# A change to a kernel

A Trainium2 kernel in Tile for eight cores. Each change is traced through the code before it is run; then its result is given, and at the end why.

## The inputs

From the reference program:

~~~python
D_MODEL = 1024
BATCH = 1
SEQ = 512
DEPTH = 1
N_MEM = 256
GRID_W = 64
HY_W = 512
NA_HEADS = 8
NA_HEAD_DIM = 64
NA_W = NA_HEADS * NA_HEAD_DIM
NA_WIN_ROWS = 8
NA_WIN_COLS = 16
SC_W = 512
XA_HEADS = 4
XA_HEAD_DIM = D_MODEL // XA_HEADS
D_FF = 2816
HY_ORDER = 2
HY_EMB = 33
HY_HIDDEN = 64
HY_FAST_DECAY = 0.3
HY_SLOW_DECAY = 1.5
HY_TARGET = 1e-2
N_BRANCH = 3
EPS = 1e-6
PROJ_W = 3 * HY_W + 3 * NA_W + 3 * SC_W + N_BRANCH * D_MODEL
kernel_name = "hybrid_hyena_natten_shortconv_encoder"
_drawn_inputs = setup_float32
def setup_float32(seed: int = 0) -> dict:
    key = jax.random.key(0)
    ks = jax.random.split(key, 24)
    def nrm(k, shape, scale):
        return jax.random.normal(k, shape, jnp.float32) * scale
    return {
        "x": nrm(ks[0], (BATCH, SEQ, D_MODEL), 1.0),
        "mem": nrm(ks[1], (BATCH, N_MEM, D_MODEL), 1.0),
        "norm_gains": 1.0 + nrm(ks[2], (DEPTH, 6, D_MODEL), 0.05),
        "mem_norm": 1.0 + nrm(ks[3], (DEPTH, D_MODEL), 0.05),
        "w_in": nrm(ks[4], (DEPTH, D_MODEL, PROJ_W), D_MODEL ** -0.5),
        "gate_bias": nrm(ks[5], (DEPTH, N_BRANCH, D_MODEL), 0.02),
        "hy_short_w": nrm(ks[6], (DEPTH, 3, 3 * HY_W), 3 ** -0.5),
        "hy_w1": nrm(ks[7], (DEPTH, HY_EMB, HY_HIDDEN), HY_EMB ** -0.5),
        "hy_b1": nrm(ks[8], (DEPTH, HY_HIDDEN), 0.02),
        "hy_w2": nrm(ks[9], (DEPTH, HY_HIDDEN, HY_HIDDEN), HY_HIDDEN ** -0.5),
        "hy_b2": nrm(ks[10], (DEPTH, HY_HIDDEN), 0.02),
        "hy_w3": nrm(ks[11], (DEPTH, HY_HIDDEN, 2 * HY_ORDER * HY_W), 0.05 * HY_HIDDEN ** -0.5),
        "hy_freq": 1.0 + nrm(ks[12], (DEPTH, 2, HY_HIDDEN), 0.05),
        "hy_bias": nrm(ks[13], (DEPTH, HY_ORDER, HY_W), 0.1),
        "na_rpb": nrm(ks[14], (DEPTH, NA_HEADS, 2 * NA_WIN_ROWS - 1, 2 * NA_WIN_COLS - 1), 0.02),
        "sc_conv_w": nrm(ks[15], (DEPTH, 3, SC_W), 3 ** -0.5),
        "w_branch": nrm(ks[16], (DEPTH, N_BRANCH, HY_W, D_MODEL), HY_W ** -0.5),
        "w_out": nrm(ks[17], (DEPTH, D_MODEL, D_MODEL), D_MODEL ** -0.5),
        "xa_wq": nrm(ks[18], (DEPTH, D_MODEL, D_MODEL), D_MODEL ** -0.5),
        "xa_wkv": nrm(ks[19], (DEPTH, D_MODEL, 2 * D_MODEL), D_MODEL ** -0.5),
        "xa_wo": nrm(ks[20], (DEPTH, D_MODEL, D_MODEL), D_MODEL ** -0.5),
        "ffn_up": nrm(ks[21], (DEPTH, D_MODEL, 2 * D_FF), D_MODEL ** -0.5),
        "ffn_conv": nrm(ks[22], (DEPTH, 3, 2 * D_FF), 3 ** -0.5),
        "ffn_down": nrm(ks[23], (DEPTH, D_FF, D_MODEL), D_FF ** -0.5),
    }
def setup_float32(seed=0):
    import zlib
    import numpy as np
    out = dict(_drawn_inputs(seed))
    spreads = {}
    factors = {'gate_bias': 8.0, 'hy_b1': 8.0, 'hy_b2': 8.0, 'hy_freq': 8.0, 'na_rpb': 26.761}
    for name, (base, spread) in spreads.items():
        noise = np.random.default_rng([zlib.crc32(name.encode()), seed]).standard_normal(out[name].shape)
        drawn = base * np.exp(spread * noise) if base else spread * noise
        out[name] = __import__('jax').numpy.asarray(drawn.astype(out[name].dtype))
    for name, factor in factors.items():
        out[name] = (out[name] * factor).astype(out[name].dtype)
    return out
def setup_inputs():
    return {k: jnp.asarray(v).astype(jnp.bfloat16) for k, v in setup_float32(0).items()}
~~~

## The kernel

This version passes the check below. Parts that the changes do not touch are left out, as marked.

~~~python
import math
import ml_dtypes
import numpy as np
import concourse.bass as bass
from concourse import mybir
BF = mybir.dt.bfloat16
F32 = mybir.dt.float32
ALU = mybir.AluOpType
ACT = mybir.ActivationFunctionType
AX = mybir.AxisListType
G = [list(range(8))]
EPS = 1e-6
MAGIC = 12582912.0
ALL = ("core_a", "core_b", "hbm")
PAIR = ("core_a", "core_b")
W0 = (0, 8, 24, 32)
def input_shard_spec():
    return {
        "gate_bias": (None, None, ALL),
        "hy_bias": (None, None, ALL),
        "na_rpb": (None, ALL, None, None),
        "sc_conv_w": (None, None, ALL),
        "xa_wq": (None, "hbm", PAIR),
        "xa_wo": (None, PAIR, "hbm"),
        "ffn_down": (None, ALL, None),
    }
def _consts():
    i = np.arange(512)
    ang = np.pi * np.outer(2 * i + 1, 2 * i + 1) / 2048.0
    dft = np.stack([np.cos(ang), np.sin(ang)]).reshape(2, 4, 128, 512).transpose(2, 0, 1, 3)
    dft = np.ascontiguousarray(dft.reshape(128, 4096)).astype(ml_dtypes.bfloat16)
    w = np.pi * (2 * i + 1) / 1024.0
    cw = (np.cos(w / 2) / 512).reshape(4, 128).T
    sw = (np.sin(w / 2) / 512).reshape(4, 128).T
    fcst = np.ascontiguousarray(np.concatenate([cw, sw, -cw], 1)).astype(np.float32)
    f32 = np.float32
    t = np.linspace(0.0, 1.0, 512, dtype=f32)[:, None]
    ww = (2.0 * math.pi * np.arange(512, dtype=f32)[:, None] / 512).astype(f32)
    f = np.linspace(1e-4, 15, 16, dtype=f32)[None, :]
    z = np.concatenate([t, np.cos(f * ww), -np.sin(f * ww)], -1).astype(f32)
    zh = z.astype(ml_dtypes.bfloat16)
    zl = (z - zh.astype(f32)).astype(ml_dtypes.bfloat16)
    z66 = np.ascontiguousarray(np.concatenate([zh.T, zl.T], 1))
    deltas = np.abs(np.linspace(math.log(1e-2) / 1.5, math.log(1e-2) / 0.3, 512, dtype=f32))
    dec = np.exp(-t * deltas[None, :]).astype(f32)
    dec = np.ascontiguousarray(dec.reshape(4, 128, 8, 64).transpose(2, 1, 0, 3).reshape(8, 128, 256))
    ident = np.eye(128, dtype=f32)
    masks = np.zeros((3, 8, 16, 8, 32), f32)
    for n, ti in enumerate((0, 1, 3)):
        c = 16 * ti + np.arange(16)
        cs = np.clip(c - 8, 0, 48)
        kc = W0[ti] + np.arange(32)
        ok = (kc[None] >= cs[:, None]) & (kc[None] < cs[:, None] + 16)
        masks[n] = np.where(ok, 0.0, -1e30)[None, :, None, :]
    masks = masks.reshape(3, 128, 256)[:, ::-1].transpose(1, 0, 2).reshape(128, 768)
    cpk = np.ascontiguousarray(np.concatenate([ident, masks, ident[::-1]], 1)).astype(ml_dtypes.bfloat16)
    return dft, fcst, z66, dec, cpk
def kernel(tc, ins, outs):
    nc = tc.nc
    V, S, T, P, SY = nc.vector, nc.scalar, nc.tensor, nc.gpsimd, nc.sync
    dft_d, fc_d, z_d, dec_d, cpk_d = _consts()
    dft_d = nc.inline_tensor(dft_d, name="c_dft")
    fc_d = nc.inline_tensor(fc_d, name="c_fc")
    z_d = nc.inline_tensor(z_d, name="c_z")
    dec_d = nc.inline_tensor(dec_d, name="c_dec")
    cpk_d = nc.inline_tensor(cpk_d, name="c_pk")
    scr2 = nc.dram_tensor("rpb_win", [3, 16, 480], BF)
    scr = nc.dram_tensor("rpb_pad", [15, 64], BF)
    pid = SY.partition_id()
    ds = bass.ds
    from contextlib import ExitStack
    with ExitStack() as es:
        main_pool = es.enter_context(tc.sbuf_pool(name="sb", bufs=1))
        wk2 = es.enter_context(tc.sbuf_pool(name="wk", bufs=2))
        es2 = ExitStack()
        pp = [
            es2.enter_context(tc.psum_pool(name="ps", bufs=4)),
            es2.enter_context(tc.psum_pool(name="tpp", bufs=4)),
        ]
        cur = [es2.enter_context(tc.sbuf_pool(name="early", bufs=1))]
        def sb(shape, dt=BF, name=None):
            return cur[0].tile(shape, dt, name=name)
        def msb(shape, dt=BF, name=None):
            return main_pool.tile(shape, dt, name=name)
        def mm():
            return pp[0].tile([128, 512], F32, name="mm")
        def tp():
            return pp[1].tile([128, 1024], BF, name="tp")
        x_sb = sb([128, 4, 1024], name="x_sb")
        xr = ins["x"][0].rearrange("(t p) n -> p t n", p=128)
        for t in range(4):
            S.dma_start(out=x_sb[:, t, :], in_=xr[:, t, :])
        dft = sb([128, 2, 4, 512], name="dft")
        dfr = dft_d[:, :].rearrange("p (a k f) -> p a k f", a=2, k=4)
        for a in range(2):
            S.dma_start(out=dft[:, a], in_=dfr[:, a])
        S.preload_act_table(ACT.Sqrt)
        w_in = ins["w_in"][0].rearrange("(k p) n -> p k n", p=128)
        def load_w(name, cols, width, off):
            w = sb([128, 8, len(cols) * width], name=name)
            for n, c in enumerate(cols):
                SY.dma_start(out=w[:, :, n * width : (n + 1) * width], in_=w_in[:, :, ds(off + c, width)])
            return w
        warmt = msb([128, 512], name="warmt")
        P.memset(warmt[:], 0)
        pad = sb([15, 64], name="pad")
# ... lines 107 to 111 left out
        SY.dma_start(out=ident_t[:], in_=cpk_d[:, 0:128])
        ident = ident_t[:]
        zt = sb([33, 2, 512], name="zt")
        SY.dma_start(out=zt[:], in_=z_d[:, :].rearrange("p (a t) -> p a t", a=2))
        w1s = sb([33, 64], name="w1s")
        SY.dma_start(out=w1s[:], in_=ins["hy_w1"][0])
        prf = sb([4, 2, 64], name="prf")
        for n, nm in ((0, "hy_b1"), (1, "hy_b2")):
            SY.dma_start(out=prf[n : n + 1], in_=ins[nm][:, :].unsqueeze(1).to_broadcast([1, 2, 64]))
        SY.dma_start(out=prf[2:4], in_=ins["hy_freq"][0].unsqueeze(1).to_broadcast([2, 2, 64]))
        prow = msb([54, 128], name="prow")
        V.memset(prow[:], 0)
        SY.dma_start(out=prow[0:48, :], in_=ins["norm_gains"][0].rearrange("a (k p) -> (a k) p", p=128))
        hs = ins["hy_short_w"][0].rearrange("a (g c) -> a g c", g=3)
        SY.dma_start(out=prow[48:51, :].rearrange("a (g c) -> a g c", g=2), in_=hs[:, 0:2, ds(o64, 64)])
        SY.dma_start(out=prow[51:54, 0:64], in_=hs[:, 2, ds(o64, 64)])
        wT0 = load_w("wT0", (0, 512), 64, o64)
        w2b = sb([128, 64], name="w2b")
        SY.dma_start(out=w2b[0:64, :], in_=ins["hy_w2"][0])
        SY.dma_start(out=w2b[64:128, :], in_=ins["hy_w2"][0])
        w3 = sb([128, 4, 64], name="w3")
        for hf in range(2):
            SY.dma_start(
# ... lines 135 to 137 left out
        SY.dma_start(out=dec[:], in_=dec_d[ds(pid, 1), :, :].rearrange("o p (t c) -> p (o t) c", t=4))
        wT1 = load_w("wT1", (1536, 2048), 64, o64)
        brow = sb([1, 128], name="brow")
        SY.dma_start(out=brow[:], in_=ins["hy_bias"][:, :, :].rearrange("o a c -> o (a c)"))
        fcst = sb([128, 12], F32, name="fcst")
        SY.dma_start(out=fcst[:], in_=fc_d[:, :])
        wnv = load_w("wnv", (2560,), 64, o64)
        mhalf = msb([128, 1], F32, name="mhalf")
        P.memset(mhalf[:], -0.5)
        epst = msb([128, 1], F32, name="epst")
        P.memset(epst[:], EPS)
        epst4 = msb([128, 1], F32, name="epst4")
        P.memset(epst4[:], 4 * EPS)
        nb = sb([128, 3, 256], name="nb")
        for n, ti in enumerate((0, 1, 3)):
            src = bass.AP(scr, W0[ti] - 16 * ti + 16, [[1, 16], [64, 15], [1, 32]])
            P.dma_start(out=scr2[n].rearrange("c (a b) -> c a b", a=15), in_=src)
        prow3 = msb([14, 128], name="prow3")
        P.memset(prow3[:], 0)
# ... lines 157 to 166 left out
        wT2 = load_w("wT2", (3584, 4096), 64, o64)
        mem = sb([128, 2, 1024], name="mem")
        SY.dma_start(out=mem[:], in_=ins["mem"][0].rearrange("(t p) n -> p t n", p=128))
        hd2 = nc.s_assert_within(pid >> 1, 0, 3) * 256
        wkv = ins["xa_wkv"][0].rearrange("(k p) n -> p k n", p=128)
        wk = sb([128, 8, 256], name="wk_sb")
        SY.dma_start(out=wk[:], in_=wkv[:, :, ds(hd2, 256)])
        wq = sb([128, 4, 256], name="wq_sb")
        SY.dma_start(out=wq[:], in_=ins["xa_wq"][0].rearrange("(k p) n -> p k n", p=128))
# ... lines 176 to 182 left out
        SY.dma_start(out=wv[:], in_=wkv[:, :, ds(hd2 + 1024, 256)])
        wo = sb([128, 2, 512], name="wo_sb")
        SY.dma_start(out=wo[:], in_=ins["xa_wo"][0].rearrange("(k p) n -> p k n", p=128))
# ... lines 186 to 200 left out
        for a in range(3):
            SY.dma_start(
                out=prow2[4 * a : 4 * a + 4, :],
                in_=fcv[a, :, ds(pid * 352, 256)].rearrange("g (j c) -> g j c", j=2),
            )
            SY.dma_start(out=prow2[12 + 2 * a : 14 + 2 * a, 0:96], in_=fcv[a, :, ds(pid * 352 + 256, 96)])
        wout = msb([128, 8, 1024], name="wout")
        SY.dma_start(out=wout[:], in_=ins["w_out"][0].rearrange("(a p) n -> p a n", p=128))
        mo = es.enter_context(tc.manual_schedule(engines={T.engine}))
        def warm(n):
            p_ = mm()
            for _ in range(n):
                T.matmul(p_[:], warmt[:, 0:128], warmt[:], start=True, stop=True)
        warm(8)
        def params(src, n):
            t_ = tp()
            T.transpose(t_[:, 0:n], src, ident[0:n, 0:n])
            g_ = msb([128, n], F32, name="gc%d" % n)
            V.tensor_copy(g_[:], t_[:, 0:n])
            return g_
        pf = params(prf[:].rearrange("p a c -> p (a c)"), 4)
        fq = sb([128, 2], F32, name="fq")
        V.tensor_scalar(fq[:], pf[:, 2:4], 1.0 / (2 * math.pi), None, op0=ALU.mult)
        bq = sb([128, 2], F32, name="bq")
        V.tensor_tensor(bq[:], pf[:, 0:2], fq[:], op=ALU.mult)
        def row_norm(src, nt, dst, tag, use_pool):
            ss = sb([128, nt], F32, name=tag + "ss")
            rs = sb([128, nt], F32, name=tag + "rs")
            for t in range(nt):
                c = slice(t, t + 1)
                junk = wk2.tile([128, 1024], BF, name="junk")
                if t % 2:
                    V.tensor_tensor_reduce(
                        junk[:], src[:, t, :], src[:, t, :], 1.0, 0.0, op0=ALU.mult, op1=ALU.add, accum_out=ss[:, c]
                    )
                else:
                    S.activation(junk[:], src[:, t, :], ACT.Square, accum_out=ss[:, c])
                if use_pool:
                    V.tensor_scalar(rs[:, c], ss[:, c], 1.0 / 1024, EPS, op0=ALU.mult, op1=ALU.add)
                    P.tensor_tensor(rs[:, c], rs[:, c], mhalf[:, 0:1], op=ALU.pow)
                else:
                    last = S.activation(rs[:, c], ss[:, c], ACT.Sqrt, scale=1.0 / 1024, bias=epst[:])
                    V.reciprocal(rs[:, c], rs[:, c])
                V.tensor_scalar(dst[:, t, :], src[:, t, :], rs[:, c], None, op0=ALU.mult)
            return None if use_pool else last
        def sin_layer(p_, col, dst):
            y = wk2.tile([128, 256], F32, name="fy")
            V.tensor_scalar(y[:], p_[:, 0:256], fq[:, col : col + 1], bq[:, col : col + 1], op0=ALU.mult, op1=ALU.add)
            n_ = wk2.tile([128, 256], F32, name="fn")
            V.tensor_scalar(n_[:], y[:], MAGIC, MAGIC, op0=ALU.add, op1=ALU.subtract)
            V.tensor_tensor(y[:], y[:], n_[:], op=ALU.subtract)
            return S.activation(dst[:], y[:], ACT.Sin, scale=6.283185)
        p2 = mm()
        for hf in range(2):
            for a in range(2):
                T.matmul(
                    p2[64 * hf : 64 * hf + 64, 0:256], w1s[:], zt[:, a, 256 * hf : 256 * hf + 256],
                    start=(a == 0), stop=(a == 1),
                )
        warm(12)
        xn = x_sb
        lastn = row_norm(x_sb, 4, xn, "x", False)
        with tc.issue_after(lastn.ins):
            S.preload_act_table(ACT.Sin)
        hT = sb([128, 8, 512], name="hT")
        h1 = sb([128, 256], F32, name="h1")
        sin_layer(p2, 0, h1)
        w2f = sb([128, 128], F32, name="w2f")
        V.memset(w2f[:], 0)
        for hf in range(2):
            q = slice(64 * hf, 64 * hf + 64)
            V.tensor_copy(w2f[q, q], w2b[q, :])
        gc = params(prow[:], 54)
        gc3 = params(prow3[:], 14)
        def gain(n):
            return gc[:, 8 * n : 8 * n + 8]
        gbh = msb([128, 3], F32, name="gbh")
        V.tensor_scalar(gbh[:], gc3[:, 8:11], 0.5, None, op0=ALU.mult)
        pairm = msb([128, 128], F32, name="pairm")
        for c in range(2):
            V.tensor_tensor(pairm[:, 64 * c : 64 * c + 64], ident[:, 0:64], ident[:, 64:128], op=ALU.add)
        hbank = [tp() for _ in range(4)]
        for t in range(4):
            for k in range(8):
                o = (k % 2) * 512 + t * 128
                T.transpose(hbank[k // 2][:, o : o + 128], xn[:, t, k * 128 : k * 128 + 128], ident)
        for k in range(8):
            src = hbank[k // 2][:, (k % 2) * 512 : (k % 2) * 512 + 512]
            if k // 2 % 2:
                S.activation(hT[:, k, :], src, ACT.Copy, scale=gc[:, k : k + 1])
            else:
                V.tensor_scalar(hT[:, k, :], src, gc[:, k : k + 1], None, op0=ALU.mult)
        p2 = mm()
        T.matmul(p2[:, 0:256], w2f[:], h1[:], start=True, stop=True)
        h2 = sb([128, 256], BF, name="h2")
        last_sin = sin_layer(p2, 1, h2)
        with tc.issue_after(last_sin.ins):
            S.preload_act_table(ACT.Exp)
        ysend = sb([128, 8, 3, 64], name="ysend")
        gsend = sb([128, 8, 3, 64], name="gsend")
        def ysl(p0, p1, b):
            return ysend[p0:p1, :, b, :]
        def proj(w, c0, c1):
            p_ = mm()
            for k in range(8):
                T.matmul(p_[0 : c1 - c0, :], w[:, k, c0:c1], hT[:, k, :], start=(k == 0), stop=(k == 7))
            return p_
        def conv3(dst, src, taps, m):
            S.activation(dst[0:m, :], src[0:m, :], ACT.Copy, scale=taps[1])
            V.scalar_tensor_tensor(dst[0:m, 1:512], src[0:m, 0:511], taps[0], dst[0:m, 1:512], op0=ALU.mult, op1=ALU.add)
            V.scalar_tensor_tensor(dst[0:m, 0:511], src[0:m, 1:512], taps[2], dst[0:m, 0:511], op0=ALU.mult, op1=ALU.add)
        diag = sb([128, 3, 128], name="diag")
        for a in range(3):
            V.tensor_scalar(diag[:, a, :], ident, gc[:, 48 + a : 49 + a], None, op0=ALU.mult)
        c0 = sb([128, 514], name="c0")
        V.memset(c0[:, 0:514:513], 0)
        pT0 = proj(wT0, 0, 128)
        S.activation(c0[:, 1:513], pT0[:], ACT.Copy)
        hd = sb([128, 4, 4, 64], F32, name="hd")
        for t2 in range(2):
            p_ = mm()
            q = slice(64 * t2, 64 * t2 + 64)
            for tt in range(2):
                T.matmul(
                    p_[:, tt * 256 : tt * 256 + 256], h2[q, tt * 128 : tt * 128 + 128],
                    w3[q].rearrange("p g c -> p (g c)"), start=True, stop=True,
                )
            for tt in range(2):
# ... lines 329 to 336 left out
        V.memset(hdv[0:1, 0, 1, :], 0)
        V.tensor_tensor(hdv[0:1, 0, 0, :], hdv[0:1, 0, 0, :], brow[:], op=ALU.add)
        pT1 = proj(wT1, 0, 128)
        qT = sb([64, 512], name="qT")
        kT = sb([64, 512], name="kT")
        S.activation(
            qT[:].rearrange("p (i r c) -> p i r c", i=4, r=8),
            pT1[0:64, :].rearrange("p (r i c) -> p i r c", r=8, i=4),
            ACT.Copy,
            scale=0.125,
        )
        S.activation(kT[:], pT1[64:128, :], ACT.Copy)
        pv0 = mm()
        for t in range(4):
            for a in range(3):
                T.matmul(
                    pv0[:, t * 128 : t * 128 + 128], c0[:, t * 128 + a : t * 128 + a + 128], diag[:, a, :],
                    start=(a == 0), stop=(a == 2),
                )
# ... lines 356 to 359 left out
        vw = sb([128, 8, 64], name="vw")
        pvw = mm()
        for k in range(8):
            for hf in range(2):
# ... lines 364 to 368 left out
        for i in range(4):
            (S.copy if i % 2 else V.tensor_copy)(
                vwT[:, i, :].rearrange("p (r c) -> p r c", r=4),
                pvw[:, 0:256].rearrange("p (r c) -> p r c", r=4)[:, :, W0[i] : W0[i] + 32],
            )
        hpm = sb([128, 4, 2, 128], name="hpm")
        V.tensor_tensor(hpm[:, :, 0, :], hdv[:, :, 0, :], hdv[:, :, 1, :], op=ALU.add)
        V.tensor_tensor(hpm[:, :, 1, :], hdv[:, :, 0, :], hdv[:, :, 1, :], op=ALU.subtract)
        kre = sb([128, 2, 4, 64], F32, name="kre")
        kim = sb([128, 2, 4, 64], F32, name="kim")
        for ft in range(4):
            p_ = mm()
            for cs in range(2):
                for k in range(4):
                    T.matmul(
                        p_[:, cs * 256 : cs * 256 + 256],
                        dft[:, cs, k, ft * 128 : ft * 128 + 128],
                        hpm[:, k].rearrange("p a c -> p (a c)"),
                        start=(k == 0),
# ... lines 388 to 390 left out
            ka = wk2.tile([128, 2, 2, 64], F32, name="ka")
            S.activation(ka[:, 0], pv[:, 0, 0], ACT.Copy, scale=fcst[:, ft : ft + 1])
            S.activation(ka[:, 1], pv[:, 1, 1], ACT.Copy, scale=fcst[:, 8 + ft : 9 + ft])
            V.scalar_tensor_tensor(kre[:, :, ft], pv[:, 1, 0], fcst[:, 4 + ft : 5 + ft], ka[:, 0], op0=ALU.mult, op1=ALU.add)
            V.scalar_tensor_tensor(kim[:, :, ft], pv[:, 0, 1], fcst[:, 4 + ft : 5 + ft], ka[:, 1], op0=ALU.mult, op1=ALU.add)
        def spectrum(rhs, o, yri):
            zz = [mm(), mm()]
            for cs in range(2):
                for ft in range(4):
                    for k in range(4):
                        T.matmul(
                            zz[cs][:, ft * 64 : ft * 64 + 64],
                            dft[:, cs, k, ft * 128 : ft * 128 + 128],
                            rhs(k),
                            start=(k == 0),
                            stop=(k == 3),
                        )
            kr = kre[:, o].rearrange("p f c -> p (f c)")
            ki = kim[:, o].rearrange("p f c -> p (f c)")
            za = wk2.tile([128, 2, 256], BF, name="za")
            zb = wk2.tile([128, 2, 256], BF, name="zb")
            V.tensor_tensor(za[:, 0], zz[0][:, 0:256], kr, op=ALU.mult)
            V.tensor_tensor(zb[:, 1], zz[0][:, 0:256], ki, op=ALU.mult)
            V.tensor_tensor(zb[:, 0], zz[1][:, 0:256], ki, op=ALU.mult)
            V.tensor_tensor(yri[:, 0], za[:, 0], zb[:, 0], op=ALU.add)
            V.tensor_tensor(za[:, 1], zz[1][:, 0:256], kr, op=ALU.mult)
            V.tensor_tensor(yri[:, 1], za[:, 1], zb[:, 1], op=ALU.subtract)
        yri = sb([128, 2, 256], name="yri")
        spectrum(lambda k: vx[:, k, 0:64], 0, yri)
        nbm = sb([128, 3, 256], name="nbm")
        P.tensor_tensor(nbm[:], nb[:], cpk[:, 0:768].rearrange("p (a b) -> p a b", a=3), op=ALU.add)
        k3 = kT[:].rearrange("p (r c) -> p r c", r=8)
        pr = sb([128, 4, 256], name="pr")
# ... lines 424 to 426 left out
        for i2 in range(2):
            p_ = mm()
            for ii in range(2):
                i = 2 * i2 + ii
                o = p_[:, ii * 256 : ii * 256 + 256]
                T.matmul(o, cpk[:, 768:896], nbm[:, (0, 1, 1, 2)[i], :], start=True, stop=False)
                T.matmul(
                    o, qT[:, 128 * i : 128 * i + 128], k3[:, :, W0[i] : W0[i] + 32], start=False, stop=True
                )
            V.tensor_reduce(
                nmx[:, 2 * i2 : 2 * i2 + 2], p_[:].rearrange("p (a b) -> p a b", a=2), axis=AX.X, op=ALU.max, negate=True
            )
            for ii in range(2):
                i = 2 * i2 + ii
                S.activation(
                    pr[:, i, :], p_[:, ii * 256 : ii * 256 + 256], ACT.Exp, bias=nmx[:, i : i + 1],
                    accum_out=psm[:, i : i + 1],
                )
        V.reciprocal(prc[:], psm[:])
        pT3 = proj(wT3, 0, 128)
        x2c = sb([64, 512], name="x2c")
        conv3(x2c, pT3, [gc[0:64, 51 + a : 52 + a] for a in range(3)], 64)
        bg = sb([64, 512], name="bg")
        S.activation(bg[:], pT3[64:128, :], ACT.Copy)
        zp = mm()
        for t in range(4):
            n_ = 0
            for cs in range(2):
                for ft in range(4):
                    T.matmul(
                        zp[:, t * 64 : t * 64 + 64],
                        dft[:, cs, ft, t * 128 : t * 128 + 128],
                        yri[:, cs, ft * 64 : ft * 64 + 64],
                        start=(n_ == 0),
                        stop=(n_ == 7),
                    )
                    n_ += 1
        z2 = sb([128, 4, 64], name="z2")
        V.tensor_tensor(z2[:], zp[:, 0:256].rearrange("p (t c) -> p t c", t=4), vx[:, :, 64:128], op=ALU.mult)
        pT2 = proj(wT2, 0, 128)
        xs = sb([64, 512], name="xs")
        S.activation(xs[:], pT2[64:128, :], ACT.Copy)
        cx = sb([64, 512], name="cx")
        V.tensor_tensor(cx[:], pT2[0:64, :], xs[:], op=ALU.mult)
        cc_ = sb([64, 512], name="cc_")
        conv3(cc_, cx, [gc3[0:64, 11 + a : 12 + a] for a in range(3)], 64)
        V.tensor_tensor(
            ysl(0, 64, 2), cc_[:].rearrange("p (s r) -> p s r", s=8), bg[:].rearrange("p (s r) -> p s r", s=8), op=ALU.mult
        )
        V.tensor_copy(ysl(64, 128, 2), ysl(0, 64, 2))
        yri2 = sb([128, 2, 256], name="yri2")
        spectrum(lambda k: z2[:, k, :], 1, yri2)
        t_ = tp()
        for i in range(4):
            T.transpose(t_[:, i * 128 : i * 128 + 128], vwT[:, i, :], ident)
        S.activation(vw[:], t_[:, 0:512].rearrange("p (a c) -> p a c", a=8), ACT.Copy)
        pt = sb([128, 8, 128], name="pt")
        t_ = tp()
        for i in range(4):
            V.tensor_scalar(pr[:, i, :], pr[:, i, :], prc[:, i : i + 1], None, op0=ALU.mult)
            for hf in range(2):
                T.transpose(t_[:, (2 * i + hf) * 128 : (2 * i + hf + 1) * 128], pr[:, i, hf * 128 : hf * 128 + 128], ident)
        S.activation(pt[:, 0:4], t_[:, 0:512].rearrange("p (a c) -> p a c", a=4), ACT.Copy)
        V.tensor_copy(pt[:, 4:8], t_[:, 512:1024].rearrange("p (a c) -> p a c", a=4))
        po = mm()
        for i in range(4):
            for hf in range(2):
                T.matmul(
                    po[0:64, i * 128 : i * 128 + 128], vw[:, 2 * i + hf, :], pt[:, 2 * i + hf, :],
                    start=(hf == 0), stop=(hf == 1),
                )
        for i in range(4):
            S.activation(
                ysend[0:64, :, 1, 16 * i : 16 * i + 16],
                po[0:64, i * 128 : i * 128 + 128].rearrange("p (r c) -> p r c", r=8),
                ACT.Copy,
            )
        V.tensor_copy(ysl(64, 128, 1), ysl(0, 64, 1))
        memn = mem
        row_norm(mem, 2, memn, "m", True)
        memT = sb([128, 8, 256], name="memT")
        for k4 in range(2):
            t_ = tp()
            for kk in range(4):
                for t in range(2):
                    k = 4 * k4 + kk
                    T.transpose(t_[:, kk * 256 + t * 128 : kk * 256 + t * 128 + 128], memn[:, t, k * 128 : k * 128 + 128], ident)
            for kk in range(4):
                k = 4 * k4 + kk
                V.tensor_scalar(memT[:, k, :], t_[:, kk * 256 : kk * 256 + 256], gc3[:, k : k + 1], None, op0=ALU.mult)
        py = mm()
        n_ = 0
        for cs in range(2):
            for ft in range(4):
                for hf in range(2):
                    T.matmul(
                        py[64 * hf : 64 * hf + 64, 0:256], yri2[:, cs, ft * 64 : ft * 64 + 64],
                        dft[:, cs, ft, 256 * hf : 256 * hf + 256], start=(n_ == 0), stop=(n_ == 7),
                    )
                n_ += 1
        for hf in range(2):
            V.tensor_tensor(
                ysend[0:64, 4 * hf : 4 * hf + 4, 0, :],
                py[64 * hf : 64 * hf + 64, 0:256].rearrange("p (s r) -> p s r", s=4),
                x2c[:, 256 * hf : 256 * hf + 256].rearrange("p (s r) -> p s r", s=4), op=ALU.mult,
            )
        V.tensor_copy(ysl(64, 128, 0), ysl(0, 64, 0))
        def exchange2(dsts, srcs, **kw):
            with tc.collective(replica_groups=G, shared_outs=dsts, sems=2) as cc:
                incs = [cc.remote_dma_broadcast_einops(d, x, remote_sem=r, **kw) for d, x, r in zip(dsts, srcs, cc.sems)]
                for d, r, inc in zip(dsts, cc.sems, incs):
                    cc.wait_inc(r, inc, acquire=[d])
        def exchange(dst, src, stream=None, **kw):
            with tc.collective(replica_groups=G, shared_outs=[dst], sems=1, stream=stream) as cc:
                (r,) = cc.sems
                inc = cc.remote_dma_broadcast_einops(dst, src, remote_sem=r, **kw)
                cc.wait_inc(r, inc, acquire=[dst])
        yrecv = msb([128, 8, 3, 64], name="yrecv")
# ... lines 545 to 548 left out
        kmT = sb([128, 2, 256], name="kmT")
        p_ = mm()
        for dt_ in range(2):
            for k in range(8):
                T.matmul(
                    p_[:, dt_ * 256 : dt_ * 256 + 256], wk[:, k, dt_ * 128 : dt_ * 128 + 128], memT[:, k, :],
                    start=(k == 0), stop=(k == 7),
                )
        S.activation(kmT[:], p_[:].rearrange("p (a c) -> p a c", a=2), ACT.Copy)
        wqT = sb([128, 2, 512], name="wqT")
        t_ = tp()
        for it in range(4):
            for dt_ in range(2):
                T.transpose(
                    t_[:, dt_ * 512 + it * 128 : dt_ * 512 + it * 128 + 128], wq[:, it, dt_ * 128 : dt_ * 128 + 128], ident
                )
        V.tensor_copy(wqT[:], t_[:].rearrange("p (a c) -> p a c", a=2))
        asend = sb([128, 4, 256], name="asend")
        g2h = sb([128, 4], F32, name="g2h")
        t_ = tp()
        T.transpose(t_[:, 0:4], g2r[:], ident[0:4, 0:4])
        V.tensor_scalar(g2h[:], t_[:, 0:4], 1.0 / 16, None, op0=ALU.mult)
        for i2 in range(2):
            p_ = mm()
            for ii in range(2):
                it = 2 * i2 + ii
# ... lines 575 to 579 left out
            for ii in range(2):
                it = 2 * i2 + ii
                V.tensor_scalar(asend[:, it, :], p_[:, ii * 256 : ii * 256 + 256], g2h[:, it : it + 1], None, op0=ALU.mult)
        vmT = sb([128, 2, 256], name="vmT")
        p_ = mm()
        for dt_ in range(2):
            for k in range(8):
                T.matmul(
                    p_[:, dt_ * 256 : dt_ * 256 + 256], wv[:, k, dt_ * 128 : dt_ * 128 + 128], memT[:, k, :],
                    start=(k == 0), stop=(k == 7),
                )
        S.activation(vmT[:], p_[:].rearrange("p (a c) -> p a c", a=2), ACT.Copy)
        usend = msb([128, 2, 512], name="usend")
        for mt in range(2):
            p_ = mm()
            for dt_ in range(2):
                T.matmul(p_[:], vmT[:, dt_, mt * 128 : mt * 128 + 128], wo[:, dt_, :], start=(dt_ == 0), stop=(dt_ == 1))
            S.activation(usend[:, mt, :], p_[:], ACT.Copy)
        for b in range(3):
            pg = proj(wG, 128 * b, 128 * b + 128)
            lasta = S.activation(
                gsend[:, :, b, :], pg[:].rearrange("p (s r) -> p s r", s=8), ACT.Tanh, bias=gbh[:, b : b + 1], scale=0.5
            )
        grecv = msb([128, 8, 3, 64], name="grecv")
        exchange(
            grecv[:].rearrange("p s b r -> p s (b r)"), gsend[:].rearrange("p s b r -> p s (b r)"),
            rearrange="R p S f -> S p R f",
        )
        a_all = msb([128, 8, 1024], name="a_all")
        exchange(a_all[:], asend[:].rearrange("p a b -> p (a b)"), repeat="R p f -> S p R f")
        with tc.issue_after(lasta.ins):
            S.preload_act_table(ACT.Sqrt)
        es2.close()
        pp[0] = es.enter_context(tc.psum_pool(name="ps2", bufs=7, reuse_waits="tile"))
        pp[1] = es.enter_context(tc.psum_pool(name="tpp2", bufs=1, reuse_waits="tile"))
        cur[0] = es.enter_context(tc.sbuf_pool(name="late", bufs=1, reuse_waits="tile"))
        wk3 = es.enter_context(tc.sbuf_pool(name="wk3", bufs=2, reuse_waits="tile"))
        u_all = sb([128, 8, 1024], name="u_all")
        exchange(u_all[:], usend[:].rearrange("p a b -> p (a b)"), repeat="R p f -> S p R f")
# ... lines 619 to 623 left out
        for b in range(3):
            p_ = mm()
            for j in range(8):
                for a in range(4):
# ... lines 628 to 632 left out
            V.scalar_tensor_tensor(
                u_[:], grecv[:, :, b, :], 1.0, p_[:].rearrange("p (k r) -> p k r", k=8), op0=ALU.add, op1=ALU.mult
            )
            us.append(u_)
        mg = sb([128, 8, 64], name="mg")
        V.tensor_tensor(mg[:], us[0][:], us[1][:], op=ALU.add)
        V.tensor_tensor(mg[:], mg[:], us[2][:], op=ALU.add)
        def halves_mm(terms):
            p_ = mm()
            n = len(terms)
            for i, (lhs, rhs) in enumerate(terms):
                for c in range(2):
                    T.matmul(p_[64 * c : 64 * c + 64, :], lhs, rhs(c), start=(i == 0), stop=(i == n - 1))
            return p_
        def rstd(ss, bias, name):
            p_ = mm()
            n = len(ss)
            for i, a in enumerate(ss):
                T.matmul(p_[:, 0:1], pairm[:], a, start=(i == 0), stop=(i == n - 1))
            rs = sb([128, 1], F32, name=name)
            rstd.last = S.activation(rs[:], p_[:, 0:1], ACT.Sqrt, scale=1.0 / 1024, bias=bias[:])
            V.reciprocal(rs[:], rs[:])
            return rs
        def sumsq(src, name):
            ss = sb([128, 1], F32, name=name)
            junk = wk3.tile([128, 512], BF, name="junk3")
            S.activation(junk[:], src, ACT.Square, accum_out=ss[:])
            return ss[:]
        def norm_residual(p_, bias, g, res, name):
            ss = sumsq(p_[:], name + "ss")
            og = sb([128, 512], F32, name=name + "og")
            V.tensor_tensor(og[:], p_[:], g, op=ALU.mult)
            rs = rstd([ss], bias, name + "rs")
            ob = sb([128, 512], name=name + "b")
            V.scalar_tensor_tensor(ob[:], og[:], rs[:], res, op0=ALU.mult, op1=ALU.add)
            of = sb([128, 512], F32, name=name + "f")
            V.scalar_tensor_tensor(of[:], og[:], rs[:], res, op0=ALU.mult, op1=ALU.add)
            return ob, of
# ... lines 671 to 685 left out
        t_ = tp()
# ... lines 687 to 713 left out
        t_ = tp()
# ... lines 715 to 762 left out
        JM = ((0, 128), (1, 128), (2, 96))
        ups = [(j, m, g, mm()) for j, m in JM for g in range(2)]
        def up_part(t, q):
            j, m, g, p_ = t
            for jj in range(2):
                for c in range(2):
                    T.matmul(
                        p_[0:m, :], wup[:, c * 4 + 2 * q + jj, g, 128 * j : 128 * j + m], halls[q][:, :, jj, c, :],
                        start=(q == 0 and jj == 0 and c == 0), stop=(q == 1 and jj == 1 and c == 1),
                    )
        for t in ups[:2]:
            up_part(t, 0)
        for i, t in enumerate(ups):
# ... lines 776 to 779 left out
            cv = wk3.tile([128, 512], BF, name="cv%d" % g)
            cols = [(4 * a + 2 * g + j) if j < 2 else (12 + 2 * a + g) for a in range(3)]
            conv3(cv, p_, [gf[0:m, c : c + 1] for c in cols], m)
            if g == 0:
                ge = wk3.tile([128, 512], BF, name="ge")
# ... lines 785 to 815 left out
        for hh in range(2):
# ... lines 817 to 820 left out
            junk = wk3.tile([128, 512], BF, name="junk3")
# ... lines 822 to 845 left out
~~~

## The check

Each version is built for the chip and then run in the instruction-level simulator with its race detector on. The run must end, and the outputs must be finite and agree with the reference within bounds. A version can fail by a data race, a semaphore race, a deadlock, NaN or inf, wrong values, a read of memory that it has not written, or a refusal by the build. The simulator fills memory that was never written with NaN and refuses most reads of bytes that still belong to an earlier tile. Tile gives a tile its slot at its first write; tiles of one tag take their slots in the order in which the code first writes them, while other ready work may be reordered; a deadlock over slots is found when the kernel is built.

## Change 1, to the kernel above

~~~diff
--- before.py
+++ after.py
@@ -90,11 +90,6 @@
         xr = ins["x"][0].rearrange("(t p) n -> p t n", p=128)
         for t in range(4):
             S.dma_start(out=x_sb[:, t, :], in_=xr[:, t, :])
-        dft = sb([128, 2, 4, 512], name="dft")
-        dfr = dft_d[:, :].rearrange("p (a k f) -> p a k f", a=2, k=4)
-        for a in range(2):
-            S.dma_start(out=dft[:, a], in_=dfr[:, a])
-        S.preload_act_table(ACT.Sqrt)
         w_in = ins["w_in"][0].rearrange("(k p) n -> p k n", p=128)
         def load_w(name, cols, width, off):
             w = sb([128, 8, len(cols) * width], name=name)
@@ -122,6 +117,10 @@
         prow = msb([54, 128], name="prow")
         V.memset(prow[:], 0)
         SY.dma_start(out=prow[0:48, :], in_=ins["norm_gains"][0].rearrange("a (k p) -> (a k) p", p=128))
+        dft = sb([128, 2, 4, 512], name="dft")
+        dfr = dft_d[:, :].rearrange("p (a k f) -> p a k f", a=2, k=4)
+        for a in range(2):
+            SY.dma_start(out=dft[:, a], in_=dfr[:, a])
         hs = ins["hy_short_w"][0].rearrange("a (g c) -> a g c", g=3)
         SY.dma_start(out=prow[48:51, :].rearrange("a (g c) -> a g c", g=2), in_=hs[:, 0:2, ds(o64, 64)])
         SY.dma_start(out=prow[51:54, 0:64], in_=hs[:, 2, ds(o64, 64)])
@@ -207,22 +206,20 @@
         wout = msb([128, 8, 1024], name="wout")
         SY.dma_start(out=wout[:], in_=ins["w_out"][0].rearrange("(a p) n -> p a n", p=128))
         mo = es.enter_context(tc.manual_schedule(engines={T.engine}))
+        em = ExitStack()
+        em.enter_context(tc.manual_schedule(engines={V.engine, S.engine}))
+        S.preload_act_table(ACT.Sqrt)
         def warm(n):
             p_ = mm()
             for _ in range(n):
                 T.matmul(p_[:], warmt[:, 0:128], warmt[:], start=True, stop=True)
-        warm(8)
+        warm(7)
         def params(src, n):
-            t_ = tp()
-            T.transpose(t_[:, 0:n], src, ident[0:n, 0:n])
+            t_ = mm()
+            T.matmul(t_[:, 0:n], src, ident[0:n, 0:n], start=True, stop=True)
             g_ = msb([128, n], F32, name="gc%d" % n)
             V.tensor_copy(g_[:], t_[:, 0:n])
             return g_
-        pf = params(prf[:].rearrange("p a c -> p (a c)"), 4)
-        fq = sb([128, 2], F32, name="fq")
-        V.tensor_scalar(fq[:], pf[:, 2:4], 1.0 / (2 * math.pi), None, op0=ALU.mult)
-        bq = sb([128, 2], F32, name="bq")
-        V.tensor_tensor(bq[:], pf[:, 0:2], fq[:], op=ALU.mult)
         def row_norm(src, nt, dst, tag, use_pool):
             ss = sb([128, nt], F32, name=tag + "ss")
             rs = sb([128, nt], F32, name=tag + "rs")
@@ -257,12 +254,54 @@
                     p2[64 * hf : 64 * hf + 64, 0:256], w1s[:], zt[:, a, 256 * hf : 256 * hf + 256],
                     start=(a == 0), stop=(a == 1),
                 )
-        warm(12)
+        warm(4)
+        pf = params(prf[:].rearrange("p a c -> p (a c)"), 4)
+        fq = sb([128, 2], F32, name="fq")
+        V.tensor_scalar(fq[:], pf[:, 2:4], 1.0 / (2 * math.pi), None, op0=ALU.mult)
+        bq = sb([128, 2], F32, name="bq")
+        V.tensor_tensor(bq[:], pf[:, 0:2], fq[:], op=ALU.mult)
         xn = x_sb
-        lastn = row_norm(x_sb, 4, xn, "x", False)
-        with tc.issue_after(lastn.ins):
-            S.preload_act_table(ACT.Sin)
         hT = sb([128, 8, 512], name="hT")
+        xss = sb([128, 4], F32, name="xss")
+        xrs = sb([128, 4], F32, name="xrs")
+        def x_sq(t):
+            c = slice(t, t + 1)
+            junk = wk2.tile([128, 1024], BF, name="junk")
+            if t % 2:
+                V.tensor_tensor_reduce(
+                    junk[:], x_sb[:, t, :], x_sb[:, t, :], 1.0, 0.0, op0=ALU.mult, op1=ALU.add, accum_out=xss[:, c]
+                )
+            else:
+                S.activation(junk[:], x_sb[:, t, :], ACT.Square, accum_out=xss[:, c])
+        def x_sqrt(t):
+            c = slice(t, t + 1)
+            S.activation(xrs[:, c], xss[:, c], ACT.Sqrt, scale=1.0 / 1024, bias=epst[:])
+        def x_scale(t):
+            c = slice(t, t + 1)
+            V.reciprocal(xrs[:, c], xrs[:, c])
+            V.tensor_scalar(xn[:, t, :], x_sb[:, t, :], xrs[:, c], None, op0=ALU.mult)
+        hbank = [tp() for _ in range(4)]
+        def x_tr(t):
+            for k in range(8):
+                o = (k % 2) * 512 + t * 128
+                T.transpose(hbank[k // 2][:, o : o + 128], xn[:, t, k * 128 : k * 128 + 128], ident)
+        x_sq(0)
+        x_sqrt(0)
+        x_sq(1)
+        x_sq(2)
+        x_scale(0)
+        x_tr(0)
+        x_sq(3)
+        x_sqrt(1)
+        x_sqrt(2)
+        x_sqrt(3)
+        S.preload_act_table(ACT.Sin)
+        x_scale(1)
+        x_tr(1)
+        x_scale(2)
+        x_tr(2)
+        x_scale(3)
+        x_tr(3)
         h1 = sb([128, 256], F32, name="h1")
         sin_layer(p2, 0, h1)
         w2f = sb([128, 128], F32, name="w2f")
@@ -279,23 +318,19 @@
         pairm = msb([128, 128], F32, name="pairm")
         for c in range(2):
             V.tensor_tensor(pairm[:, 64 * c : 64 * c + 64], ident[:, 0:64], ident[:, 64:128], op=ALU.add)
-        hbank = [tp() for _ in range(4)]
-        for t in range(4):
-            for k in range(8):
-                o = (k % 2) * 512 + t * 128
-                T.transpose(hbank[k // 2][:, o : o + 128], xn[:, t, k * 128 : k * 128 + 128], ident)
         for k in range(8):
             src = hbank[k // 2][:, (k % 2) * 512 : (k % 2) * 512 + 512]
             if k // 2 % 2:
                 S.activation(hT[:, k, :], src, ACT.Copy, scale=gc[:, k : k + 1])
             else:
                 V.tensor_scalar(hT[:, k, :], src, gc[:, k : k + 1], None, op0=ALU.mult)
+        diag = sb([128, 3, 128], name="diag")
+        for a in range(3):
+            V.tensor_scalar(diag[:, a, :], ident, gc[:, 48 + a : 49 + a], None, op0=ALU.mult)
         p2 = mm()
         T.matmul(p2[:, 0:256], w2f[:], h1[:], start=True, stop=True)
         h2 = sb([128, 256], BF, name="h2")
         last_sin = sin_layer(p2, 1, h2)
-        with tc.issue_after(last_sin.ins):
-            S.preload_act_table(ACT.Exp)
         ysend = sb([128, 8, 3, 64], name="ysend")
         gsend = sb([128, 8, 3, 64], name="gsend")
         def ysl(p0, p1, b):
@@ -309,13 +344,11 @@
             S.activation(dst[0:m, :], src[0:m, :], ACT.Copy, scale=taps[1])
             V.scalar_tensor_tensor(dst[0:m, 1:512], src[0:m, 0:511], taps[0], dst[0:m, 1:512], op0=ALU.mult, op1=ALU.add)
             V.scalar_tensor_tensor(dst[0:m, 0:511], src[0:m, 1:512], taps[2], dst[0:m, 0:511], op0=ALU.mult, op1=ALU.add)
-        diag = sb([128, 3, 128], name="diag")
-        for a in range(3):
-            V.tensor_scalar(diag[:, a, :], ident, gc[:, 48 + a : 49 + a], None, op0=ALU.mult)
         c0 = sb([128, 514], name="c0")
         V.memset(c0[:, 0:514:513], 0)
         pT0 = proj(wT0, 0, 128)
         S.activation(c0[:, 1:513], pT0[:], ACT.Copy)
+        S.preload_act_table(ACT.Exp)
         hd = sb([128, 4, 4, 64], F32, name="hd")
         for t2 in range(2):
             p_ = mm()
@@ -443,11 +476,9 @@
                     accum_out=psm[:, i : i + 1],
                 )
         V.reciprocal(prc[:], psm[:])
+        memn = mem
+        row_norm(mem, 2, memn, "m", True)
         pT3 = proj(wT3, 0, 128)
-        x2c = sb([64, 512], name="x2c")
-        conv3(x2c, pT3, [gc[0:64, 51 + a : 52 + a] for a in range(3)], 64)
-        bg = sb([64, 512], name="bg")
-        S.activation(bg[:], pT3[64:128, :], ACT.Copy)
         zp = mm()
         for t in range(4):
             n_ = 0
@@ -464,22 +495,16 @@
         z2 = sb([128, 4, 64], name="z2")
         V.tensor_tensor(z2[:], zp[:, 0:256].rearrange("p (t c) -> p t c", t=4), vx[:, :, 64:128], op=ALU.mult)
         pT2 = proj(wT2, 0, 128)
-        xs = sb([64, 512], name="xs")
-        S.activation(xs[:], pT2[64:128, :], ACT.Copy)
-        cx = sb([64, 512], name="cx")
-        V.tensor_tensor(cx[:], pT2[0:64, :], xs[:], op=ALU.mult)
-        cc_ = sb([64, 512], name="cc_")
-        conv3(cc_, cx, [gc3[0:64, 11 + a : 12 + a] for a in range(3)], 64)
-        V.tensor_tensor(
-            ysl(0, 64, 2), cc_[:].rearrange("p (s r) -> p s r", s=8), bg[:].rearrange("p (s r) -> p s r", s=8), op=ALU.mult
-        )
-        V.tensor_copy(ysl(64, 128, 2), ysl(0, 64, 2))
         yri2 = sb([128, 2, 256], name="yri2")
         spectrum(lambda k: z2[:, k, :], 1, yri2)
         t_ = tp()
         for i in range(4):
             T.transpose(t_[:, i * 128 : i * 128 + 128], vwT[:, i, :], ident)
         S.activation(vw[:], t_[:, 0:512].rearrange("p (a c) -> p a c", a=8), ACT.Copy)
+        x2c = sb([64, 512], name="x2c")
+        conv3(x2c, pT3, [gc[0:64, 51 + a : 52 + a] for a in range(3)], 64)
+        bg = sb([64, 512], name="bg")
+        S.activation(bg[:], pT3[64:128, :], ACT.Copy)
         pt = sb([128, 8, 128], name="pt")
         t_ = tp()
         for i in range(4):
@@ -502,18 +527,16 @@
                 ACT.Copy,
             )
         V.tensor_copy(ysl(64, 128, 1), ysl(0, 64, 1))
-        memn = mem
-        row_norm(mem, 2, memn, "m", True)
-        memT = sb([128, 8, 256], name="memT")
-        for k4 in range(2):
-            t_ = tp()
-            for kk in range(4):
-                for t in range(2):
-                    k = 4 * k4 + kk
-                    T.transpose(t_[:, kk * 256 + t * 128 : kk * 256 + t * 128 + 128], memn[:, t, k * 128 : k * 128 + 128], ident)
-            for kk in range(4):
-                k = 4 * k4 + kk
-                V.tensor_scalar(memT[:, k, :], t_[:, kk * 256 : kk * 256 + 256], gc3[:, k : k + 1], None, op0=ALU.mult)
+        xs = sb([64, 512], name="xs")
+        S.activation(xs[:], pT2[64:128, :], ACT.Copy)
+        cx = sb([64, 512], name="cx")
+        V.tensor_tensor(cx[:], pT2[0:64, :], xs[:], op=ALU.mult)
+        cc_ = sb([64, 512], name="cc_")
+        conv3(cc_, cx, [gc3[0:64, 11 + a : 12 + a] for a in range(3)], 64)
+        V.tensor_tensor(
+            ysl(0, 64, 2), cc_[:].rearrange("p (s r) -> p s r", s=8), bg[:].rearrange("p (s r) -> p s r", s=8), op=ALU.mult
+        )
+        V.tensor_copy(ysl(64, 128, 2), ysl(0, 64, 2))
         py = mm()
         n_ = 0
         for cs in range(2):
@@ -531,6 +554,19 @@
                 x2c[:, 256 * hf : 256 * hf + 256].rearrange("p (s r) -> p s r", s=4), op=ALU.mult,
             )
         V.tensor_copy(ysl(64, 128, 0), ysl(0, 64, 0))
+        memT = sb([128, 8, 256], name="memT")
+        for k4 in range(2):
+            t_ = tp()
+            for kk in range(4):
+                for t in range(2):
+                    k = 4 * k4 + kk
+                    T.transpose(t_[:, kk * 256 + t * 128 : kk * 256 + t * 128 + 128], memn[:, t, k * 128 : k * 128 + 128], ident)
+            for kk in range(4):
+                k = 4 * k4 + kk
+                if k4:
+                    S.activation(memT[:, k, :], t_[:, kk * 256 : kk * 256 + 256], ACT.Copy, scale=gc3[:, k : k + 1])
+                else:
+                    V.tensor_scalar(memT[:, k, :], t_[:, kk * 256 : kk * 256 + 256], gc3[:, k : k + 1], None, op0=ALU.mult)
         def exchange2(dsts, srcs, **kw):
             with tc.collective(replica_groups=G, shared_outs=dsts, sems=2) as cc:
                 incs = [cc.remote_dma_broadcast_einops(d, x, remote_sem=r, **kw) for d, x, r in zip(dsts, srcs, cc.sems)]
@@ -600,6 +636,7 @@
             lasta = S.activation(
                 gsend[:, :, b, :], pg[:].rearrange("p (s r) -> p s r", s=8), ACT.Tanh, bias=gbh[:, b : b + 1], scale=0.5
             )
+        em.close()
         grecv = msb([128, 8, 3, 64], name="grecv")
         exchange(
             grecv[:].rearrange("p s b r -> p s (b r)"), gsend[:].rearrange("p s b r -> p s (b r)"),
~~~

### Trace

1. The diff, in order.
 - `dft` and its two DMAs leave the S queue for SY, between two `prow` loads. The early Sqrt preload goes.
 - `em` opens a manual schedule for V and S, with the Sqrt preload first inside it. `warm(8)` becomes 7.
 - `params` uses `mm()` and a matmul in place of `tp()` and a transpose. `pf`, `fq`, `bq` move after `warm(4)`.
 - `row_norm` on x is unrolled into `x_sq`, `x_sqrt`, `x_scale`, and the transposes into `hbank` become `x_tr`. `hbank` (four `tp` tiles) moves up.
 - `diag` moves up. The Exp preload moves behind the `c0` copy.
 - The `mem` row norm moves up. The `x2c`, `bg` and `xs`, `cx`, `cc_` blocks move down, past `spectrum(..., 1, yri2)`.
 - `memT` moves after the `py` products, with half its scaling on S. `em.close()` follows the Tanh loop.

2. `dft`. Both writers remain: `SY.dma_start(out=dft[:, a], in_=dfr[:, a])` for a = 0 and 1, each [128, 4, 512], together the whole tile. The first printed reader is the `kre` loop, far below, and Tile derives its wait from the tile's accesses. `dft_d` is made before this point. The bytes are covered, only loaded later.

3. `params` as a matmul. For `pf`, lhsT is [4, 128] and rhs is `ident[0:4, 0:4]`, so the output is [128, 4]. For `gc` it is K = 54 and for `gc3` K = 14. The Trainium skill's TensorE page states the product as `lhsT.T @ rhs`, so an identity rhs gives the transpose. Both operands are bf16 and the output is an F32 PSUM tile, which V may read. `start=True, stop=True` stands on one matmul alone in its bank, so no partial sum is cleared.

4. Names. `sin_layer` reads `fq` and `bq`, assigned before its first call. `x_scale` uses `xn`, set to `x_sb` above it. `diag` reads `gc`, made earlier. `memT` is created before `kmT` reads it. `memn` is assigned before the transposes. `xss` and `xrs` are the names and sizes the old `row_norm` gave, so there is no SBUF growth.

5. The x chain. t = 0: S Square writes `xss[:, 0]`, S Sqrt writes `xrs[:, 0]`, V takes the reciprocal and scales in place, T transposes. t = 1: V writes `xss[:, 1]` before `x_sqrt(1)`. t = 3: `x_sq(3)` precedes `x_sqrt(3)`, which precedes `x_scale(3)` and `x_tr(3)`. Can the in-place scale overwrite x before its square is read? Each `x_sq(t)` comes earlier in the code than `x_scale(t)`, so Tile keeps that write after the read. The `junk` tag has two slots and no reader beyond its writer, so it frees by itself. All four columns are written before use.

6. The `tp` tag, 4 buffers. `x_tr(0)` writes all four `hbank` tiles, so every slot is held until the `hT` copies. Does something between need a fifth? `params(prow[:], 54)` and `params(prow3[:], 14)` lie between, and `hT` needs `gc`. With the old `tp()` and V in manual order that would be a cycle. They now take `mm()`, and no other `tp()` lies in that stretch. The conversion in step 3 closes this one.

7. The early `mm` tag, 4 buffers. Order: warm, `p2`, warm, `pf`, `gc`, `gc3`, second `p2`. Before `gc3` is written, `sin_layer(p2, 0, h1)` and its read of `p2` stand earlier in the V order. The warm tiles have no reader. Even in strict rotation `gc3` would meet a freed `p2`. Nothing is stuck here.

8. The late `mm` tag is the sharp place, since V and S can no longer run ahead. Order: two attention tiles, `pT3`, `zp`, `pT2`, `zz[0]`, `zz[1]`, `po`, `py`. The attention tiles are read by `tensor_reduce` and Exp before `pT3`, so those slots return. Call the slots a to d: `pT3` a, `zp` b, `pT2` c, `zz[0]` d. `pT3` is now read only by `conv3(x2c, ...)` and `bg`, after the spectrum, and `pT2` after the attention output. Does `zz[1]` find a slot?

9. `zp` is read only by the V product into `z2`, which stands before `pT2` and the spectrum. The matmuls into `zz[0]` themselves read `z2`, so that product is already done and b is free. Tile allocates from a pool of free slots, so `zz[1]` takes b while a and c stay held: four live, no fifth. A strict rotation would ask for a, whose readers come later on V and S, and would be a cycle; free-slot allocation is what rules it out. After the spectrum's V products d and b return. `po` takes one of them after the `pT3` readers, and `py` follows the `pT2` readers. The count just fits.

10. Other cycles under three in-order engines. T, V and S all follow the code's order, so data dependencies among them point backward. `ka` is written by S then read by V in the same trip; `za` and `zb` are written and read by V. `row_norm(mem, ...)` sends V to P and back; P's pow needs only `rs` and `mhalf`, both earlier. The omitted lines 329–336, 356–359, 364–368 and 545–548 also lie in the region; their contents are not judged.

11. Activation tables. Manual S order is Sqrt preload, Square and Sqrt work, Sin preload, first Sin, Copies, second Sin, the `c0` Copy, Exp preload, then Exp. No Sqrt follows the Sin preload until `em.close()`. The `mem` norm uses S only for Square and takes its root by `ALU.pow` on P. The last Sqrt preload stays tied to `lasta`. The order of functions is consistent.

12. `memT` and the moved sends. `S.activation(..., ACT.Copy, scale=gc3[:, k : k + 1])` reads PSUM and writes SBUF with a [128, 1] scale, a form the ScalarE page allows. k4 = 0 fills k 0–3 on V, k4 = 1 fills 4–7 on S. The `ysend` parts for b = 2, 1, 0 are all written before `yrecv`'s exchange. `gsend` is unmoved. S and V do not share one `t_` tile within a trip, so a bank conflict does not arise there.

13. Forecast. The operands are legal, every moved read has its writer first, and both PSUM tags fit their four slots. The riskiest new access is the first write of `zz[1]` with `pT3` and `pT2` still unread; the earlier read of `zp` into `z2` frees its slot. The residual doubt is how nested manual schedules and the omitted lines combine. The version should pass.

Verdict before the run: it passes the check (chance of passing: 77 in 100).

### Result

The version passed the check.

## Why change 1 passed

A near version deadlocked:

~~~text
concourse.bass_interp.DeadlockException: Deadlock detected!
Tile tp_331 (needed by I-332, InstMatmult from kernel.py::219) is waiting for a slot of tag 'tp' (without tag= or offset=, a tile's tag is its name) of pool 'tpp' (bufs=4); all of that tag's slots are held by tp_263, tp_264, tp_265, tp_266.
If the tiles on a line above must be live at the same time, raise bufs= for their tag or give some of them another tag.
Core 0, ins I-334, InstTensorCopy from kernel.py::221 deadlocked waiting for instruction I-332, InstMatmult from kernel.py::219 to complete in instruction I-334
[cut]
~~~

From that version to this one:

~~~diff
--- before.py
+++ after.py
@@ -216,6 +216,6 @@
         warm(7)
         def params(src, n):
-            t_ = tp()
-            T.transpose(t_[:, 0:n], src, ident[0:n, 0:n])
+            t_ = mm()
+            T.matmul(t_[:, 0:n], src, ident[0:n, 0:n], start=True, stop=True)
             g_ = msb([128, n], F32, name="gc%d" % n)
             V.tensor_copy(g_[:], t_[:, 0:n])
~~~

The place that could most easily have broken is the `tp` tag, whose pool has `bufs=4`. The change moves `hbank = [tp() for _ in range(4)]` up, and `x_tr(0)` writes all four tiles. They stay held until the `hT` loop reads them, and that loop needs `gc[:, k : k + 1]`, which comes from `params(prow[:], 54)`, called after `x_tr(3)` and before the loop.

In the near version `params` took its tile with `tp()`. The message shows the result: `tp_331` waits for a slot of tag 'tp' while "all of that tag's slots are held by tp_263, tp_264, tp_265, tp_266". These four are, by the code, the `hbank` tiles. The copy I-334 waits for I-332, so `gc` or `gc3` never arrives and the slots are never freed. Which of the two calls made `tp_331` the message does not say; likely the first, for `gc`.

The lines `t_ = mm()` and `T.matmul(t_[:, 0:n], src, ident[0:n, 0:n], start=True, stop=True)` take the tile from the other pool. The deciding rule, from the message: a tile waits until a slot of its tag is free. By the TensorE page's `lhsT.T @ rhs`, the product with the identity is the same transpose. In the original kernel both `params` calls stood before the first write of `hbank`.

On a chip. No chip run of this version is shown, and a pass in the simulator leaves that open.

The trace in hindsight. Step 6 decided it: it counted four held `hbank` tiles, found the two `params` calls between them and the `hT` copies, and named the cycle that `tp()` would give, which the near version's run shows.

One wording is loose. Step 8: "V and S can no longer run ahead" is true only of code order within each engine. The hunk holds V and S to code order; what the order forbids is overtaking within an engine, and an engine may still run ahead of the others. Its slot count does not rest on this.

The pass settles the doubt in step 13 about nested schedules and left-out lines for the build and the simulator. It also shows that `zz[1]` gets a slot. Step 9 took free-slot allocation from Tile's description; a strict rotation was not run.

To carry over. When tiles of a tag are first written earlier, so that they fill every slot of it, check whether anything needed before their release takes a tile of the same tag, helper functions such as `params` included.
